# A change to a kernel

A Trainium2 kernel in raw Bass. Each change is traced through the code before it is run; then its result is given, and at the end why.

## The inputs

From the reference program:

~~~python
D_MODEL = 1024
BATCH = 1
SEQ = 1024
DEPTH = 1
DEC_BATCH = 8
DEC_SEQ = 8
PAST_LEN = 8192
PAGE_SIZE = 128
N_META = 16
H_R = 8
HD_R = 64
C_R = H_R * HD_R
D_W_LORA = 64
D_A_LORA = 64
D_G_LORA = 128
P_R = 3 * C_R + D_W_LORA + D_A_LORA + D_G_LORA
LNX_EPS = 64e-5
H_A = 8
H_KV = 4
HD_A = 64
C_A = H_A * HD_A
C_KV = H_KV * HD_A
H_IDX = 8
D_IDX = 64
TOPK_MAX = 256
P_A = C_A + 2 * C_KV + H_IDX * D_IDX + H_IDX + D_IDX
ROPE_THETA = 500000.0
ROT_FRAC = 4
Q_BLOCK = 128
P_G = 2 * D_MODEL
N_IN = P_R + P_A + P_G
D_FF = ((8 * D_MODEL // 3 + 127) // 128) * 128
CONV_W = 3
RMS_EPS = 1e-6
kernel_name = 'hybrid_rwkv7_dsa_step'
~~~

The reference program's inputs, by name, type and shape:

~~~text
x_prompt: float32 [1, 1024, 1024]
x_sample: float32 [8, 8, 1024]
cache_k: float32 [1, 640, 128, 4, 64]
cache_v: float32 [1, 640, 128, 4, 64]
cache_kidx: float32 [1, 640, 128, 64]
state_rwkv: float32 [1, 8, 8, 64, 64]
state_rwkv_shift: float32 [1, 8, 1792]
state_ffn_conv: float32 [1, 8, 2, 2816]
page_table: int32 [8, 64]
meta_tokens: float32 [16, 1024]
norm1_g: float32 [1, 1024]
w_in: float32 [1, 1024, 5448]
rwkv_mu: float32 [1, 1792]
rwkv_w0: float32 [1, 512]
rwkv_w_w2: float32 [1, 64, 512]
rwkv_a0: float32 [1, 512]
rwkv_w_a2: float32 [1, 64, 512]
rwkv_w_g2: float32 [1, 128, 512]
rwkv_k_k: float32 [1, 512]
rwkv_k_a: float32 [1, 512]
rwkv_r_k: float32 [1, 8, 64]
rwkv_lnx_g: float32 [1, 512]
rwkv_lnx_b: float32 [1, 512]
w_br_rwkv: float32 [1, 512, 1024]
w_br_attn: float32 [1, 512, 1024]
w_out: float32 [1, 1024, 1024]
norm2_g: float32 [1, 1024]
w_up: float32 [1, 1024, 5632]
conv_w: float32 [1, 3, 2816]
conv_b: float32 [1, 2816]
w_down: float32 [1, 2816, 1024]
final_norm_g: float32 [1024]
~~~

## The kernel

This version passes the check below. Parts that the changes do not touch are left out, as marked.

~~~python
import concourse.bass as bass
from concourse import mybir
from contextlib import ExitStack
F32 = mybir.dt.float32
I32 = mybir.dt.int32
U32 = mybir.dt.uint32
ALU = mybir.AluOpType
ACT = mybir.ActivationFunctionType
AX = mybir.AxisListType
D = 1024
KD = D // 128
N_META, SEQ = 16, 1024
TP = N_META + SEQ
NSEQ, QS = 8, 8
TS = NSEQ * QS
R = TP + TS
# ... lines 17 to 19 left out
HD = 64
P_R, P_A = 1792, 1608
# ... lines 22 to 27 left out
def norm(nc, ctx, K, tag, x, gain, xT, ident, ahead=()):
    with ExitStack() as sc:
# ... lines 30 to 32 left out
        ss = sc.enter_context(nc.sbuf_tensor(f"{tag}_ss", [128, NB], F32))
# ... lines 34 to 38 left out
        g_in, summed, rooted, scaled, turned, stored = (
            nc.alloc_semaphore(name=f"{tag}_{n}")
            for n in ("g_in", "summed", "rooted", "scaled", "turned", "stored"))
        with nc.Block() as block:
            @block.sync
            def _(sp):
                sp.dma_start(g[:, :], gain.rearrange("(k p) -> p k", p=128),
                             allow_slow_non_contiguous=True).then_inc(g_in, 16)
                for b, (r, n) in enumerate(BLOCKS):
# ... lines 48 to 50 left out
                    if 2 <= b and ahead:
                        dst, src, arrived = ahead[b - 2]
# ... lines 53 to 92 left out
def dsa_project(nc, W, w_loaded, cos, sin, xT, ident, T, k_out, v_out, ki_out, S):
    NC4 = P_A // 4
    with ExitStack() as sc:
# ... lines 96 to 100 left out
        PG = sc.enter_context(nc.psum_tensor("pa_PG", [128, 4, 512], F32))
        PT = sc.enter_context(nc.psum_tensor("pa_PT", [128, 12, 128], F32))
        written = [nc.alloc_semaphore(name=f"pa_written{i}") for i in range(2)]
        cs_in, gemm_done, copied, roped, turned, stored, spilled = (
            nc.alloc_semaphore(name=f"pa_{n}")
# ... lines 106 to 187 left out
CH = 64
COLS = [(0, 368), (368, 368), (736, 368)]
def prompt_and_project(nc, I, T, xT, ya_dram, PM_dram, shift_out, gates, ident):
# ... lines 191 to 194 left out
    with ExitStack() as sc:
        sc.enter_context(nc.cleanup_on_exit())
        def sb(name, shape, dt=F32):
            return sc.enter_context(nc.sbuf_tensor(f"dp_{name}", shape, dt))
# ... lines 199 to 210 left out
        W = sb("W", [128, 2, KD, 256])
# ... lines 212 to 224 left out
        (small_in, later_in, dotted, rectified, weighted, masked, scored, peaked, expd, tiled, untiled, summed,
         normed, placed, zeroed, product, copied, mixed, sent) = (nc.alloc_semaphore(name=f"dp_{n}") for n in names)
        w_in, gate_out, pm_out, ya_out = (
            [nc.alloc_semaphore(name=f"dp_{n}{i}") for i in range(2)] for n in ("w_in", "gate_out", "pm_out", "ya_out"))
# ... lines 229 to 247 left out
        with nc.Block() as block:
# ... lines 249 to 390 left out
            def _(act):
                fill = iter(range(NU))
                def evacuate(u):
# ... lines 394 to 404 left out
                    act.wait_ge(product, u + 1)
# ... lines 406 to 426 left out
                def attention(j):
                    i, n, m = QB[j]
                    tiles = tiles0[j]
                    for h in range(8):
                        u = 8 * j + h
                        act.wait_ge(peaked, u + 1)
                        act.activation(P[0:n, u % 2, 0:m], P[0:n, u % 2, 0:m], ACT.Exp,
                                       bias=npeak[0:n, u % 2:u % 2 + 1], scale=HD ** -0.5,
                                       accum_out=den[0:n, j % 2, h:h + 1])
                        act.drain().then_inc(expd, 1)
                        if u >= 2:
                            act.wait_ge(summed, u - 1)
# ... lines 439 to 461 left out
                act.wait_ge(small_in, 32)
# ... lines 463 to 473 left out
            def _(pool):
# ... lines 475 to 477 left out
                pool.wait_ge(small_in, 32)
# ... lines 479 to 497 left out
            def _(dve):
# ... lines 499 to 536 left out
                def peak_of(j, h):
# ... lines 538 to 540 left out
                    if u >= 2:
                        dve.wait_ge(summed, u - 1)
                    dve.tensor_tensor_reduce(out=P[0:n, u % 2, 0:m], in0=PSC[0:n, 0:m], in1=MASK[0:n, 0:m],
                                             scale=1.0, scalar=-3.4e38, op0=ALU.add, op1=ALU.max,
# ... lines 545 to 549 left out
                def normalise(j):
                    i, n, m = QB[j]
                    dn = den[0:n, j % 2, :]
                    dve.wait_ge(summed, 8 * j + 8)
# ... lines 554 to 561 left out
                    dve.drain().then_inc(normed, 1)
# ... lines 563 to 580 left out
def sample_scores(nc, S, I, SC, ident):
    with ExitStack() as sc:
        sc.enter_context(nc.cleanup_on_exit())
        def sb(name, shape, dt=F32):
            return sc.enter_context(nc.sbuf_tensor(f"ss_{name}", shape, dt))
# ... lines 586 to 598 left out
        PK = sc.enter_context(nc.psum_tensor("ss_PK", [128, 2, 4, 128], F32))
        PS = sc.enter_context(nc.psum_tensor("ss_PS", [128, 2, 512], F32))
        PW = sc.enter_context(nc.psum_tensor("ss_PW", [16, 2, 512], F32))
        small_in, q_in, zeroed, ready, idx_ready, woven, turned, evacuated, dotted, rectified, weighted, \
            placed, sent = (
                nc.alloc_semaphore(name=f"ss_{n}") for n in (
                    "small_in", "q_in", "zeroed", "ready", "idx_ready", "woven", "turned", "evacuated",
                    "dotted", "rectified", "weighted", "placed", "sent"))
        kx_in = [nc.alloc_semaphore(name=f"ss_kx_in{i}") for i in range(2)]
        with nc.Block() as block:
            @block.sync
            def _(sp):
                for dst, src in ((pt[:, :], I["pt_half"]), (half[:, :], I["half"]), (KIT[:, :], S["kiT"]),
                                 (sel[:, :], I["sel16"])):
                    sp.dma_start(dst, src).then_inc(small_in, 16)
                wi = S["wi"].rearrange("(p s q) h -> s h q p", s=2, q=8)
                for s in range(2):
                    for h in range(8):
                        sp.dma_start(wcol[16 * h + 8 * s:16 * h + 8 * s + 8, :], wi[s, h],
                                     allow_slow_non_contiguous=True).then_inc(small_in, 16)
# ... lines 619 to 643 left out
            def _(act):
                def weave(p):
                    for s in range(2):
# ... lines 647 to 649 left out
                        act.activation(KXI[:, :, s, :], KX[:, s, :].rearrange("p (o d) -> p o d", d=HD),
                                       ACT.Copy).then_inc(woven, 1)
# ... lines 652 to 663 left out
            def _(pe):
                pe.wait_ge(q_in, 16 * 16)
                pe.wait_ge(ready, 1)
                for g in range(4 * NCH + 2):
# ... lines 668 to 687 left out
                    if g >= 2:
# ... lines 689 to 693 left out
                        pe.matmul(PW[:, e % 2, 0:w], WB[:, e // NCH, :], RL[:, e % 2, 0:w],
                                  start=True, stop=True).then_inc(weighted, 1)
            @block.vector
            def _(dve):
                dve.wait_ge(small_in, 16 * 20)
                dve.tensor_scalar(idx[:, :], pt[:, :], 2.0, half[:, 0:1], ALU.mult, ALU.add)
# ... lines 700 to 703 left out
                def place(e):
# ... lines 705 to 708 left out
                    if c < 16:
                        dve.tensor_copy(
                            SC16[:, 0:PAST].rearrange("q (l o) -> q o l", o=64)[:, 4 * c:4 * c + 4, :],
                            PW[:, e % 2, :].rearrange("q (o l) -> q o l", o=4)).then_inc(placed, 1)
                    else:
                        dve.tensor_copy(SC16[:, PAST:PAST + QS], PW[:, e % 2, 0:QS]).then_inc(placed, 1)
                for g in range(4 * NCH):
                    p, c = g // NCH, g % NCH
                    if g >= 2:
                        dve.wait_ge(dotted, g - 1)
                    if c < 16:
                        dve.wait_ge(turned, 16 * p + c + 1)
                        dve.tensor_copy(KTC[:, g % 2, :],
                                        PK[:, g % 2].rearrange("p o l -> p (o l)")).then_inc(evacuated, 1)
                    else:
                        for s in range(2):
                            b = 2 * p + s
                            last = dve.tensor_copy(KTC[64 * s:64 * s + 64, g % 2, 0:QS],
                                                   KIT[64 * s:64 * s + 64, 8 * b:8 * b + 8])
                        last.then_inc(evacuated, 1)
                    if g >= 3:
                        place(g - 3)
# ... lines 731 to 897 stand in the diff
        def sb(name, shape, dt=F32):
            return sc.enter_context(nc.sbuf_tensor(f"rc_{name}", shape, dt))
        XP = sb("XP", [128, 5, 4, CH])
        masks = sb("masks", [128, 18, CH])
        RM, MV, RN, BK = (sb(n, [128, 3, 4, 128]) for n in ("RM", "MV", "RN", "BK"))
        Z2 = sb("Z2", [128, 3, 4, CH])
        ZT2, Q2 = (sb(n, [128, 2, 4, CH]) for n in ("ZT2", "Q2"))
        W1, WT, U = (sb(n, [128, 4, CH]) for n in ("W1", "WT", "U"))
        ST = sb("ST", [128, 4, CH])
        SS = sb("SS", [128, 4, NSEQ, CH])
        big, big2 = (sb(n, [128, NSEQ, CH]) for n in ("big", "big2"))
        seqm = sb("seqm", [128, NSEQ])
        lng = sb("lng", [128, 4])
        pairs = sb("pairs", [128, 128])
        hsum = sb("hsum", [128, 4, 8])
        hback = sb("hback", [8, 4, 128])
        var = sb("var", [8, 3, 368])
        SQ = sb("SQ", [128, 2, 368])
        YN = sb("YN", [128, 2, 368])
        A0, A1, B0, B1, G0, G1, C0, C1 = (
            sc.enter_context(nc.psum_tensor(f"rc_P{i}", [128, 512], F32)) for i in range(8))
        AA, BB, GG = (A0, A1), (B0, B1), (G0, G1)
        names = ("small_in", "started", "padded", "gram", "g_dve", "g_act", "w1_done", "w1_read", "wt_read", "u_done",
                 "u_read", "y_done", "y_read", "s_done", "s_read", "spread", "sent", "ss_in", "mean_done", "centred",
                 "squared", "var_done", "var_read", "deviated", "rooted", "back_done", "gated", "yr_ready")
        (small_in, started, padded, gram, g_dve, g_act, w1_done, w1_read, wt_read, u_done, u_read, y_done, y_read,
         s_done, s_read, spread, sent, ss_in, mean_done, centred, squared, var_done, var_read, deviated, rooted, back_done,
         gated, yr_ready) = (nc.alloc_semaphore(name=f"rc_{n}") for n in names)
        z_ready, q_done, q_read, t_done, t_read, z_done = (
            [nc.alloc_semaphore(name=f"rc_{n}{i}") for i in range(2)]
# ... lines 928 to 937 left out
        before = lambda c: sum(levels(x) for x in range(c % 2, c, 2))
# ... lines 939 to 941 left out
        def rows(c, g, i, p):
            if c == SHORT:
                return XP[g, i, p, :]
            src = (PM[g, p], PM[g, 12 + p], F["B"][g, p], PM[g, 4 + p], PM[g, 8 + p])[i]
# ... lines 946 to 951 left out
        with nc.Block() as block:
            @block.sync
            def _(sp):
                for dst, src in ((masks[:, :, :], I["masks"]), (seqm[:, :], I["seqm"]),
                                 (lng[:, :], I["lng"]), (pairs[:, :], I["ones_pair"]),
                                 (hsum[:, :, :], I["hsum"]), (hback[:, :, :], I["hback"])):
                    sp.dma_start(dst, src).then_inc(small_in, 16)
# ... lines 959 to 963 left out
                for j, (c, w) in enumerate(COLS):
                    sp.wait_ge(yr_ready, j + 1)
                    sp.dma_start(yr_dram[:, :, c:c + w], F["G"][:, :, c:c + w]).then_inc(sent, 16)
# ... lines 967 to 978 left out
            def _(pe):
# ... lines 980 to 988 left out
                def gram_b(n):
# ... lines 990 to 993 left out
                    each(G0, of(n, BE), both(n), 128, 0, 128).then_inc(gram, 1)
                def gram_t(n):
# ... lines 996 to 998 left out
                    each(G1, of(n, VV), eye, CH, CH, 128).then_inc(gram, 1)
                def gram_k(n):
                    pe.wait_ge(g_dve, 3 * n + 1)
                    each(G0, of(n, KK), both(n), 128, 0, 128).then_inc(gram, 1)
                def rows_bk(n):
                    pe.wait_ge(g_dve, 3 * n + 2)
                    each(G1, of(n, BE), eye, CH, 0, 128)
                    each(G1, of(n, KK), eye, CH, CH, 128).then_inc(gram, 1)
# ... lines 1007 to 1048 left out
                def chain_u(c):
                    pe.wait_ge(w1_read, c + 1)
                    pe.wait_ge(z_ready[c % 2], readied(c) + levels(c) + 1)
                    each(C0, lambda g, p: Z2[g, c % 3, p, :], lambda g, p: W1[g, p, :]).then_inc(u_done, 1)
# ... lines 1053 to 1094 left out
                def back(j):
                    c, w = COLS[j]
                    pe.wait_ge(rooted, j + 1)
                    for p in range(4):
# ... lines 1099 to 1101 left out
                        pe.matmul((C0, C1, G0, G1)[p][:, 0:w], hback[:, p, :], var[:, j, 0:w],
                                  start=True, stop=True).then_inc(back_done, 1)
                pe.wait_ge(small_in, 16 * 6)
# ... lines 1105 to 1145 left out
                for j, (c, w) in enumerate(COLS):
# ... lines 1147 to 1154 left out
                    for p in range(4):
                        pe.wait_ge(squared, 4 * j + p + 1)
# ... lines 1157 to 1161 left out
            def _(act):
                def copy_t(n, l):
                    s = n % 2
                    act.wait_ge(t_done[s], before(n) + l + 1)
                    act.activation(ZT2[:, s], half(BB[s]), ACT.Copy).then_inc(t_read[s], 1)
                for c in range(-2, NCK):
# ... lines 1168 to 1170 left out
                    if 0 <= c < SAMPLE:
                        act.wait_ge(w1_done, c + 1)
                        act.activation(W1[:, :, :], half(C0), ACT.Copy).then_inc(w1_read, 1)
                    if c == SAMPLE:
                        act.wait_ge(w1_done, c + 1)
                        act.activation(WT[:, :, :], half(C0), ACT.Copy).then_inc(wt_read, 1)
                        act.wait_ge(w1_done, c + 2)
                        act.activation(W1[:, :, :], half(C0), ACT.Copy).then_inc(w1_read, 1)
                    if ahead:
                        copy_t(x, 2)
                    if c >= 0:
                        act.wait_ge(u_done, c + 1)
                        act.activation(U[:, :, :], half(C0), ACT.Copy).then_inc(u_read, 1)
                    if new:
                        copy_t(n, 0)
                    if c >= 0:
                        r, w = row0(c), width(c)
                        act.wait_ge(y_done, c + 1)
                        act.activation(YR[:, :, r:r + w], half(C1)[:, :, 0:w], ACT.Copy).then_inc(y_read, 1)
# ... lines 1190 to 1195 left out
                    if new:
                        act.wait_ge(gram, 4 * n + 4)
                        act.activation(BK[:, n % 3], halves(G1), ACT.Copy).then_inc(g_act, 1)
                for u, (j, p) in enumerate(UNITS):
# ... lines 1200 to 1203 left out
                    act.activation(SQ[:, u % 2, 0:w], YR[:, p, c:c + w], ACT.Square).then_inc(squared, 1)
                    if p == 3:
                        act.wait_ge(var_read, j + 1)
                        act.activation(var[:, j, 0:w], var[:, j, 0:w], ACT.Sqrt).then_inc(deviated, 1)
            @block.vector
            def _(dve):
# ... lines 1210 to 1220 left out
                def gram_t(n):
                    dve.wait_ge(gram, 4 * n + 2)
                    dve.tensor_tensor(MV[:, n % 3], halves(G1), two(kind(n, 2)), ALU.mult).then_inc(g_dve, 1)
                def gram_k(n):
                    dve.wait_ge(gram, 4 * n + 3)
                    dve.tensor_tensor(RN[:, n % 3], halves(G0), two(kind(n, 4)), ALU.mult).then_inc(g_dve, 1)
# ... lines 1227 to 1286 left out
                    dve.scalar_tensor_tensor(z, z, lng[:, p:p + 1], F["RKK"][:, p, c:c + w], ALU.mult, ALU.add)
                    dve.drain()
                    dve.tensor_tensor(F["G"][:, p, c:c + w], z, F["G"][:, p, c:c + w], ALU.mult)
# ... lines 1290 to 1339 left out
def tail(nc, I, S, SC_dram, gates, yr_dram, ya_dram, v_out, conv_out, y, ident):
    W = 368
    PW = TP - 2 * W
    HALF_F = NF // 2
    with ExitStack() as sc:
        sc.enter_context(nc.cleanup_on_exit())
        def sb(name, shape, dt=F32):
            return sc.enter_context(nc.sbuf_tensor(f"tl_{name}", shape, dt))
        Z = sb("Z", [128, 16 * 1024])
# ... lines 1349 to 1352 left out
        VB, IB, keep, key, hit0, hit1 = (slot256(i) for i in range(6))
        K2, PG2, H2a, H2b, ROW2 = (Z[:, 6152 + 128 * i:6280 + 128 * i] for i in range(5))
        YT = Z[:, 8192:11136].rearrange("p (j k n) -> p j k n", j=2, k=4)
        G = Z[:, 11136:12608].rearrange("p (i n) -> p i n", i=4)
# ... lines 1357 to 1366 left out
        SQ = sb("SQ", [128, 2, W])
# ... lines 1368 to 1374 left out
        ones = sb("ones", [128, 128])
# ... lines 1376 to 1395 left out
        R0, R1, R2, PSUM_S, K0, K1, PSS, PY = (
            sc.enter_context(nc.psum_tensor(f"tl_P{i}", [128, 512], F32)) for i in range(8))
# ... lines 1398 to 1404 left out
        (small_in, sc_in, list_in, late_in, yr_in, ya_in, zeroed, branched, merged, projected, x1_done, squared,
# ... lines 1406 to 1408 left out
         g_ready) = (
             nc.alloc_semaphore(name=f"tl_{n}") for n in names)
        freed = [nc.alloc_semaphore(name=f"tl_freed{i}") for i in range(3)]
        wm_in, g_in, xr_in, wu_in, wd_in, kv_in, y_out = (
            [nc.alloc_semaphore(name=f"tl_{n}{i}") for i in range(k)]
# ... lines 1414 to 1427 left out
        with nc.Block() as block:
            @block.sync
            def _(sp):
                def load_wm(i):
# ... lines 1432 to 1438 left out
                    src = I["wb"][:, m] if m < KD else I["wo"][:, m - KD]
# ... lines 1440 to 1510 left out
            def _(pe):
# ... lines 1512 to 1516 left out
                def sums(i):
                    pe.wait_ge(squared, i + 1)
                    t = i % KD
                    if t == 0 and i:
                        pe.wait_ge(rooted, i // KD)
                    pe.matmul(PSUM_S[:, 0:W], ones[:, :], SQ[:, i % 2, :], start=t == 0,
                              stop=t == KD - 1).then_inc(sq_used, 1)
# ... lines 1524 to 1554 left out
                def rows(g):
# ... lines 1556 to 1691 left out
            def _(act):
# ... lines 1693 to 1697 left out
                def root(n):
# ... lines 1699 to 1701 left out
                    act.activation(RS[:, :], PSUM_S[:, 0:W], ACT.Sqrt, bias=eps[:, 0:1],
                                   scale=1.0 / D).then_inc(rooted, 1)
                def rows(g):
# ... lines 1705 to 1755 left out
                def slot(s):
# ... lines 1757 to 1763 left out
                    if s >= 2 and s % 2 == 0 and s < 34:
# ... lines 1765 to 1768 left out
                        act.activation(P[:, h % 2, :], PSS[0:32, 0:NK], ACT.Exp, bias=st[:, h % 2, 1:2],
                                       scale=HD ** -0.5, accum_out=st[:, h % 2, 2:3])
# ... lines 1771 to 1815 left out
            def _(pool):
# ... lines 1817 to 1838 left out
                for n in range(TS):
                    if n >= 16 and n % 4 == 0:
                        pool.wait_ge(summed, n // 4 - 3)
# ... lines 1842 to 1847 left out
            def _(dve):
# ... lines 1849 to 1892 left out
                def scale(n):
                    dve.wait_ge(rooted, n + 1)
                    dve.reciprocal(RS[:, :], RS[:, :])
                    dve.drain()
                    if n and n % 2 == 0:
                        dve.wait_ge(turned, 3 * n)
                    for t in range(KD):
                        dve.scalar_tensor_tensor(XN[:, t, :], X1[:, t, :], gains[:, n % 2, t:t + 1], RS[:, :],
                                                 ALU.mult, ALU.mult).then_inc(xn_done, 1)
# ... lines 1902 to 1968 left out
                def slot(s):
# ... lines 1970 to 1980 left out
                    if s >= 2 and s % 2 == 0 and s < 34:
# ... lines 1982 to 1986 left out
                        dve.drain().then_inc(normed, 1)
                def finish(s):
                    h = (s - 4) // 2
                    r = 4 * h
                    dve.wait_ge(summed, h + 1)
# ... lines 1992 to 1997 left out
                dve.wait_ge(small_in, 32)
# ... lines 1999 to 2049 left out
def program(nc, I, O, stop=99):
    ctx = ExitStack()
    with ctx:
        def sb(name, shape, dt=F32):
            return ctx.enter_context(nc.sbuf_tensor(name, shape, dt))
# ... lines 2055 to 2057 left out
        S = {"qT": scratch("qT", (128, 4, TS)), "qiT": scratch("qiT", (128, 4, TS)),
             "kT": scratch("kT", (128, 2, TS)), "kiT": scratch("kiT", (128, TS)), "wi": scratch("wi", (TS, 8))}
        PM_dram = scratch("PM_dram", (P_R // 128, 128, R))
# ... lines 2061 to 2064 left out
        with ExitStack() as hold:
            def sh(name, shape):
                return hold.enter_context(nc.sbuf_tensor(name, shape, F32))
# ... lines 2068 to 2070 left out
            with ExitStack() as first:
                W = first.enter_context(nc.sbuf_tensor("pa_W", [128, KD, P_A], F32))
                w_loaded = [nc.alloc_semaphore(name=f"pa_w_loaded{k}") for k in range(KD)]
# ... lines 2074 to 2079 left out
        with ExitStack() as hold:
            def sr(name, shape):
                return hold.enter_context(nc.sbuf_tensor(name, shape, F32))
            early = sr("early", [128, 3 * 4 * R])
            F = {n: early[:, 4 * R * i:4 * R * i + 4 * R].rearrange("p (c r) -> p c r", c=4)
                 for i, n in enumerate(("B", "G", "RKK"))}
            PM = sr("PM", [128, 16, R])
            F["A"] = PM[:, 12:16]
            PL = sr("PL", [128, 4, 25])
            with ExitStack() as lowrank:
                PML = lowrank.enter_context(nc.sbuf_tensor("PML", [128, 2, R], F32))
# ... lines 2091 to 2093 left out
def copy(nc, t, o, name):
    with nc.cleanup_on_exit():
        d = nc.alloc_semaphore(name=name)
# ... lines 2097 to 2101 left out
def shape_constants():
    import numpy as np
    f = np.float32
    half = HD // 8
    inv = f(500000.0) ** (-np.arange(half, dtype=f) / half)
    pos = np.concatenate([np.arange(TP), np.tile(PAST + np.arange(QS), NSEQ)]).astype(f)
    angle = pos[:, None] * inv.astype(f)[None, :]
    def by_block(a):
        out = np.zeros((NB * 128, half), f)
        out[:R] = a
        return out.reshape(NB, 128, half).transpose(1, 0, 2)
    p = np.arange(128)
    h, s, q = p // 16, p // 8 % 2, p % 8
    expand = np.zeros((NSEQ, QS, NSEQ, QS, 8), f)
    for b in range(NSEQ):
        for i in range(QS):
            expand[b, i, b, i, :] = 1
    row = p % 64
    S1, T1 = row[:, None], np.arange(CH)[None, :]
    beside = lambda b: (S1 // b % 2 == 0) & (T1 // b == S1 // b + 1)
    seq = S1 // QS == T1 // QS
    upper, lower, upto, full = S1 < T1, S1 > T1, S1 <= T1, S1 >= 0 * T1
    masks = [upto, beside(1), lower, full, upto, upper,
             upto & seq, beside(1), lower & seq, full, upto & seq, upper & seq]
    masks += [beside(2 ** l) for l in range(1, 6)] + [S1 == T1]
    of_pair = (p[:, None] // 64 + 2 * np.arange(4)[None, :])[:, :, None] == np.arange(8)
    keep = np.ones(R, f)
    keep[0:TP:CH] = 0
    keep[TP:R:QS] = 0
    return {
        "cos": by_block(np.cos(angle)), "sin": by_block(np.sin(angle)), "ident": np.eye(128, dtype=f),
        "half": (p % 2).astype(f)[:, None], "sel16": ((s * 8 + q)[:, None] == np.arange(16)).astype(f),
        "late": np.where(np.arange(QS)[None, :] > (p % QS)[:, None], f(LOW), f(0)),
        "expand4": expand.reshape(TS, 16, 32), "ones_all": np.ones((128, 128), f),
        "own": (np.arange(TS)[:, None] // QS == np.arange(NSEQ)).astype(f),
# ... lines 2137 to 2142 stand in the diff
    }
def laid_out(a):
    import numpy as np
    col = lambda v, n: v.reshape(n, 128).T
    pt = a["page_table"]
    tiled = lambda w: w.reshape(-1, 128, w.shape[1]).transpose(1, 0, 2)
    dsa = a["w_in"][0][:, P_R:P_R + P_A]
    q = dsa[:, 0:512].reshape(D, 2, 2, 2, HD).transpose(0, 1, 3, 2, 4).reshape(D, 512)
    dsa = np.concatenate([q, dsa[:, 512:768], dsa[:, 1024:1536], dsa[:, 1544:1608], dsa[:, 768:1024],
                          dsa[:, 1536:1544]], 1)
    tiles = lambda w: w.reshape(-1, 128, w.shape[1] // 128, 128).transpose(1, 2, 0, 3)
    attn = a["w_br_attn"][0].reshape(2, 2, 2, HD, D).transpose(0, 2, 1, 3, 4).reshape(512, D)
    wb = np.stack([tiles(a["w_br_rwkv"][0]), tiles(attn)], 2)
    wu = np.stack([tiles(a["w_up"][0][:, :DFF]), tiles(a["w_up"][0][:, DFF:])], 3)
    x = np.concatenate([a["meta_tokens"], a["x_prompt"][0], a["x_sample"].reshape(TS, D)])
    vecs = [a[n][0].reshape(-1) for n in ("rwkv_w0", "rwkv_a0", "rwkv_k_k", "rwkv_k_a", "rwkv_r_k")]
    return {
        "x": x,
        "norm1_g": a["norm1_g"][0], "gains": np.stack([col(a["norm2_g"][0], 8), col(a["final_norm_g"], 8)], 1),
        "w_rw": np.concatenate([tiled(a["w_in"][0][:, c:c + 256])[:, None] for c in
                                [256 * p for p in range(7)] + [P_R + P_A + 256 * p for p in range(8)]], 1),
        "w_dsa": tiled(dsa), "wb": wb.reshape(128, 8, 1024), "wo": tiles(a["w_out"][0]).reshape(128, 8, 1024),
        "wu": wu.reshape(128, NF, 2048), "wd": tiles(a["w_down"][0]).reshape(128, 8, NF * 128),
        "xt": tiled(x.T),
        "w_w2": a["rwkv_w_w2"][0], "w_a2": a["rwkv_w_a2"][0], "w_g2": a["rwkv_w_g2"][0],
        "cache_kidx": a["cache_kidx"].reshape(NPOOL * 2, PAGE // 2 * HD),
        "cache_kv": np.concatenate([a[n].reshape(NPOOL * PAGE, 256) for n in ("cache_k", "cache_v")], 1),
        "pt_half": pt[:, np.arange(128) // 2].T, "pt_query": np.repeat(pt, QS, 0),
        "mu": col(a["rwkv_mu"][0], 14),
        "shift": a["state_rwkv_shift"][0].reshape(NSEQ, 14, 128).transpose(2, 1, 0),
        "rvec": np.stack([col(v, 4) for v in vecs], 1),
        "lng": col(a["rwkv_lnx_g"][0], 4), "lnb": col(a["rwkv_lnx_b"][0], 4),
        "state": a["state_rwkv"][0].reshape(NSEQ, 4, 2, 64, 64).transpose(2, 4, 1, 0, 3).reshape(128, 4, NSEQ, 64),
        "conv_wb": np.stack([col(a["conv_w"][0, j], NF) for j in range(3)] + [col(a["conv_b"][0], NF)], 1),
        "conv_state": a["state_ffn_conv"][0].reshape(NSEQ, 2, NF, 128).transpose(3, 2, 0, 1),
    }
_OUTS = {"y": (R, D), "k": (R, 256), "v": (R, 256), "ki": (R, 64), "shift": (128, 14, 1 + NSEQ),
         "state_p": (128, 4, 64), "state_s": (128, 4, NSEQ, 64), "conv": (128, NF, 1 + NSEQ, 2)}
def kernel(**inputs):
# ... lines 2182 to 2194 left out
    y, k, v, ki, shift, sp, ss, conv = (np.asarray(got[f"out_{n}"]) for n in _OUTS)
    shift = shift.transpose(2, 1, 0).reshape(1 + NSEQ, P_R)
    sp = sp.reshape(2, 64, 4, 64).transpose(2, 0, 3, 1).reshape(1, 1, 8, 64, 64)
# ... lines 2198 to 2207 left out
~~~

## The check

Each version is built for the chip and then run in the instruction-level simulator with its race detector on. The run must end, and the outputs must be finite and agree with the reference within bounds. A version can fail by a data race, a semaphore race, a deadlock, NaN or inf, wrong values, a read of memory that it has not written, or a refusal by the build. The simulator fills memory that was never written with NaN and refuses most reads of bytes that still belong to an earlier tile.

## Change 1, to the kernel above

~~~diff
--- before.py
+++ after.py
@@ -731,167 +731,197 @@
                 for e in range(4 * NCH - 3, 4 * NCH):
                     place(e)
 def rwkv_factors(nc, I, PM_dram, PM, PML, F, PL):
+    PARTS = [(0, 384), (384, 384), (768, 336)]
+    RESETS = [[(0, 384, CH)], [(384, 768, CH)], [(768, SEQ, CH), (SEQ, TP, TP - SEQ), (TP, R, QS)]]
+    NV = 4 * len(PARTS)
+    RATE = float(2.718281828459045 ** -0.5)
     with ExitStack() as sc:
         sc.enter_context(nc.cleanup_on_exit())
         def sb(name, shape, dt=F32):
             return sc.enter_context(nc.sbuf_tensor(f"rf_{name}", shape, dt))
         vec = sb("vec", [128, 7, 4])
+        minus = sb("minus", [128, 4])
         wa2 = sb("wa2", [128, 512])
         g2 = sb("g2", [128, 512])
         keep = sb("keep", [128, R])
         ones = sb("ones", [128, 128])
-        T1, T2, T3, EE = (sb(f"t{i}", [128, 2, R]) for i in range(4))
-        PA = sc.enter_context(nc.psum_tensor("rf_PA", [128, 3, 512], F32))
-        PB = sc.enter_context(nc.psum_tensor("rf_PB", [128, 3, 512], F32))
-        small_in, squashed, w_done, w_read, a_done, a_read, g_done, g_read, squared, sq_done, rooted, \
-            summed_log, exps, factored, root_done, bonus_done, bonus_read, shifted = (
-                nc.alloc_semaphore(name=f"rf_{n}") for n in (
-                    "small_in", "squashed", "w_done", "w_read", "a_done", "a_read", "g_done", "g_read",
-                    "squared", "sq_done", "rooted", "summed_log", "exps", "factored", "root_done",
-                    "bonus_done", "bonus_read", "shifted"))
-        low_in, k_in, r_in, v_in = (nc.alloc_semaphore(name=f"rf_{n}") for n in ("low_in", "k_in", "r_in", "v_in"))
+        hsum = sb("hsum", [128, 4, 32])
+        hback = sb("hback", [96, 4, 128])
+        inv = sb("inv", [96, 384])
+        SQ, E, T2 = (sb(n, [128, 4, R]) for n in ("SQ", "E", "T2"))
+        W0, W1, A0, A1, G0, G1, PC = (
+            sc.enter_context(nc.psum_tensor(f"rf_P{i}", [128, 512], F32)) for i in range(7))
+        PW, PA, PG = (W0, W1), (A0, A1), (G0, G1)
+        PK, PB = PW, PA
+        names = ("small_in", "low_in", "k_in", "r_in", "v_in", "squashed", "squared", "sq_done", "bounded", "rooted",
+                 "inverted", "w_done", "a_done", "g_done", "back_done", "bonus_done", "w_read", "a_read", "g_read",
+                 "summed", "mapped", "normed", "bonused", "exps", "bonus_read")
+        (small_in, low_in, k_in, r_in, v_in, squashed, squared, sq_done, bounded, rooted, inverted, w_done, a_done,
+         g_done, back_done, bonus_done, w_read, a_read, g_read, summed, mapped, normed, bonused, exps,
+         bonus_read) = (nc.alloc_semaphore(name=f"rf_{n}") for n in names)
+        at = lambda u: (u // 4, u % 4, slice(PARTS[u // 4][0], sum(PARTS[u // 4])), PARTS[u // 4][1])
         with nc.Block() as block:
             @block.sync
             def _(sp):
-                for dst, src in ((vec[:, 0:4, :], I["rvec"][:, 0:4, :]), (vec[:, 5, :], I["rvec"][:, 4, :]),
-                                 (wa2[0:64, :], I["w_w2"]), (wa2[64:128, :], I["w_a2"]), (g2[:, :], I["w_g2"]),
-                                 (keep[:, :], I["keep"]), (ones[:, :], I["ones_pair"]),
-                                 (vec[:, 6, :], I["lnb"])):
+                rows = PM_dram.rearrange("t p n -> p t n")
+                sp.dma_start(PML[:, :, :], rows[:, 12:14]).then_inc(low_in, 16)
+                for dst, src in ((wa2[0:64, :], I["w_w2"]), (wa2[64:128, :], I["w_a2"]),
+                                 (vec[:, 0:4, :], I["rvec"][:, 0:4, :])):
                     sp.dma_start(dst, src).then_inc(small_in, 16)
-                for i in range(2):
-                    sp.dma_start(PML[:, i], PM_dram[12 + i]).then_inc(low_in, 16)
-                for c in range(4):
-                    sp.dma_start(PM[:, 4 + c], PM_dram[4 + c]).then_inc(k_in, 16)
-                    sp.wait_ge(k_in, 16 * c + 16)
-                for c in range(4):
-                    sp.dma_start(PM[:, c], PM_dram[c]).then_inc(r_in, 16)
-                    sp.wait_ge(r_in, 16 * c + 16)
-                for c in range(4):
-                    sp.dma_start(PM[:, 8 + c], PM_dram[8 + c]).then_inc(v_in, 16)
-            def product(pe, out, lhsT, rhs):
-                for j, (c, w) in enumerate(COLS):
-                    last = pe.matmul(out[:, j, 0:w], lhsT, rhs[:, c:c + w], start=True, stop=True)
-                return last
+                sp.dma_start(PM[:, 4:8], rows[:, 4:8]).then_inc(k_in, 16)
+                for dst, src in ((vec[:, 5, :], I["rvec"][:, 4, :]), (vec[:, 6, :], I["lnb"]), (g2[:, :], I["w_g2"]),
+                                 (hsum[:, :, :], I["hsum32"]), (hback[:, :, :], I["hback32"]),
+                                 (keep[:, :], I["keep"]), (ones[:, :], I["ones_pair"])):
+                    sp.dma_start(dst, src).then_inc(small_in, 16)
+                sp.dma_start(PM[:, 0:4], rows[:, 0:4]).then_inc(r_in, 16)
+                sp.dma_start(PM[:, 8:12], rows[:, 8:12]).then_inc(v_in, 16)
             @block.tensor
             def _(pe):
-                pe.wait_ge(small_in, 16 * 8)
+                def bonus(u):
+                    j, c, cols, w = at(u)
+                    pe.wait_ge(bonused, u + 1)
+                    if u >= 2:
+                        pe.wait_ge(bonus_read, u - 1)
+                    pe.matmul(PB[u % 2][:, 0:w], ones[:, :], F["RKK"][:, c, cols], start=True,
+                              stop=True).then_inc(bonus_done, 1)
+                pe.wait_ge(small_in, 16 * 10)
                 pe.wait_ge(squashed, 1)
-                for c in range(4):
-                    ch = slice(128 * c, 128 * c + 128)
-                    if c >= 1:
-                        pe.wait_ge(g_read, c)
-                    product(pe, PA, wa2[0:64, ch], PML[0:64, 0]).then_inc(w_done, 1)
-                    if c >= 1:
-                        pe.wait_ge(rooted, c)
-                    product(pe, PB, wa2[64:128, ch], PML[64:128, 0]).then_inc(a_done, 1)
-                    pe.wait_ge(w_read, c + 1)
-                    product(pe, PA, g2[:, ch], PML[:, 1]).then_inc(g_done, 1)
-                    pe.wait_ge(a_read, c + 1)
-                    pe.wait_ge(squared, c + 1)
-                    product(pe, PB, ones[:, :], T1[:, c % 2]).then_inc(sq_done, 1)
-                for c in range(4):
-                    pe.wait_ge(factored, c + 1)
-                    if c == 0:
-                        pe.wait_ge(g_read, 4)
-                    elif c == 1:
-                        pe.wait_ge(rooted, 4)
-                    else:
-                        pe.wait_ge(bonus_read, c - 1)
-                    product(pe, (PA, PB)[c % 2], ones[:, :], F["RKK"][:, c]).then_inc(bonus_done, 1)
-            def evac(act, out, ps, func, bias=0.0, scale=1.0):
-                for j, (c, w) in enumerate(COLS):
-                    last = act.activation(out[:, c:c + w], ps[:, j, 0:w], func, bias=bias, scale=scale)
-                return last
+                for u in range(NV):
+                    j, c, cols, w = at(u)
+                    if u >= 2:
+                        pe.wait_ge(w_read, u - 1)
+                    pe.matmul(PW[u % 2][:, 0:w], wa2[0:64, 128 * c:128 * c + 128], PML[0:64, 0, cols], start=True,
+                              stop=True).then_inc(w_done, 1)
+                for j, (x, w) in enumerate(PARTS):
+                    for c in range(4):
+                        pe.wait_ge(squared, c + 1)
+                        last = pe.matmul(PC[32 * j:32 * j + 32, 0:w], hsum[:, c, :], SQ[:, c, x:x + w],
+                                         start=c == 0, stop=c == 3)
+                last.then_inc(sq_done, 1)
+                for u in range(NV):
+                    j, c, cols, w = at(u)
+                    if u >= 2:
+                        pe.wait_ge(a_read, u - 1)
+                    pe.matmul(PA[u % 2][:, 0:w], wa2[64:128, 128 * c:128 * c + 128], PML[64:128, 0, cols], start=True,
+                              stop=True).then_inc(a_done, 1)
+                pe.wait_ge(w_read, NV)
+                pe.wait_ge(a_read, NV)
+                pe.wait_ge(inverted, 1)
+                for u in range(NV):
+                    j, c, cols, w = at(u)
+                    if u >= 2:
+                        pe.wait_ge(normed, u - 1)
+                    pe.matmul(PK[u % 2][:, 0:w], hback[32 * j:32 * j + 32, c, :], inv[32 * j:32 * j + 32, 0:w],
+                              start=True, stop=True).then_inc(back_done, 1)
+                    if u >= 2:
+                        pe.wait_ge(g_read, u - 1)
+                    pe.matmul(PG[u % 2][:, 0:w], g2[:, 128 * c:128 * c + 128], PML[:, 1, cols], start=True,
+                              stop=True).then_inc(g_done, 1)
+                    if u >= 2:
+                        bonus(u - 2)
+                bonus(NV - 2)
+                bonus(NV - 1)
             @block.scalar
             def _(act):
-                act.wait_ge(small_in, 16 * 8)
-                act.wait_ge(low_in, 32)
+                def shift(u):
+                    j, c, cols, w = at(u)
+                    act.wait_ge(bonus_read, u + 1)
+                    act.activation(F["RKK"][:, c, cols], F["RKK"][:, c, cols], ACT.Identity, bias=vec[:, 6, c:c + 1])
+                act.wait_ge(low_in, 16)
                 act.activation(PML[0:64, 0, :], PML[0:64, 0, :], ACT.Tanh)
                 act.activation(PML[:, 1, :], PML[:, 1, :], ACT.Sigmoid)
                 act.drain().then_inc(squashed, 1)
-                def maps(c):
-                    act.wait_ge(w_done, c + 1)
-                    if c >= 2:
-                        act.wait_ge(factored, c - 1)
-                    evac(act, EE[:, c % 2], PA, ACT.Sigmoid, bias=vec[:, 0, c:c + 1]).then_inc(w_read, 1)
-                    act.wait_ge(a_done, c + 1)
-                    evac(act, F["B"][:, c], PB, ACT.Sigmoid, bias=vec[:, 1, c:c + 1]).then_inc(a_read, 1)
-                    act.wait_ge(k_in, 16 * c + 16)
-                    act.activation(T1[:, c % 2], PM[:, 4 + c, :], ACT.Square,
-                                   scale=vec[:, 2, c:c + 1]).then_inc(squared, 1)
-                    act.wait_ge(g_done, c + 1)
-                    evac(act, F["G"][:, c], PA, ACT.Copy).then_inc(g_read, 1)
-                maps(0)
+                act.wait_ge(small_in, 16 * 10)
+                for u in range(NV):
+                    j, c, cols, w = at(u)
+                    act.wait_ge(w_done, u + 1)
+                    act.activation(E[:, c, cols], PW[u % 2][:, 0:w], ACT.Sigmoid,
+                                   bias=vec[:, 0, c:c + 1]).then_inc(w_read, 1)
+                act.wait_ge(k_in, 16)
                 for c in range(4):
-                    if c + 1 < 4:
-                        maps(c + 1)
-                    t1, t2, t3, E = (t[:, c % 2] for t in (T1, T2, T3, EE))
-                    act.wait_ge(rooted, c + 1)
-                    act.activation(t1, t1, ACT.Sqrt).then_inc(root_done, 1)
-                    act.wait_ge(summed_log, c + 1)
-                    act.activation(E, t2, ACT.Exp)
-                    act.activation(t2, t2, ACT.Exp, scale=-1.0)
-                    act.activation(t3, t3, ACT.Exp)
+                    act.activation(SQ[:, c], PM[:, 4 + c, :], ACT.Square, scale=vec[:, 2, c:c + 1]).then_inc(squared, 1)
+                for u in range(NV):
+                    j, c, cols, w = at(u)
+                    act.wait_ge(a_done, u + 1)
+                    act.activation(F["B"][:, c, cols], PA[u % 2][:, 0:w], ACT.Sigmoid,
+                                   bias=vec[:, 1, c:c + 1]).then_inc(a_read, 1)
+                act.wait_ge(bounded, 1)
+                act.activation(inv[:, :], inv[:, :], ACT.Sqrt).then_inc(rooted, 1)
+                act.drain()
+                for u in range(NV):
+                    j, c, cols, w = at(u)
+                    act.activation(F["RKK"][:, c, cols], F["B"][:, c, cols], ACT.Identity, bias=vec[:, 4, c:c + 1],
+                                   scale=vec[:, 3, c:c + 1]).then_inc(mapped, 1)
+                    act.wait_ge(summed, u + 1)
+                    act.activation(E[:, c, cols], T2[:, c, cols], ACT.Exp, scale=-RATE)
+                    act.activation(T2[:, c, cols], T2[:, c, cols], ACT.Exp, scale=RATE)
                     act.drain().then_inc(exps, 1)
-                for c in range(4):
-                    act.wait_ge(bonus_read, c + 1)
-                    act.activation(F["RKK"][:, c], F["RKK"][:, c], ACT.Identity,
-                                   bias=vec[:, 6, c:c + 1]).then_inc(shifted, 1)
+                    act.wait_ge(g_done, u + 1)
+                    act.activation(F["G"][:, c, cols], PG[u % 2][:, 0:w], ACT.Copy).then_inc(g_read, 1)
+                    if u >= 4:
+                        shift(u - 4)
+                for u in range(NV - 4, NV):
+                    shift(u)
             @block.vector
             def _(dve):
-                dve.wait_ge(small_in, 16 * 8)
+                def scale(u):
+                    j, c, cols, w = at(u)
+                    A, B, r, k = F["A"][:, c], F["B"][:, c, cols], PM[:, c, cols], PM[:, 4 + c, cols]
+                    dve.wait_ge(exps, u + 1)
+                    for lo, hi, q in RESETS[j]:
+                        a, e = (t[:, lo:hi].rearrange("p (n q) -> p n q", q=q) for t in (A, E[:, c]))
+                        dve.tensor_tensor(a[:, :, 1:q], a[:, :, 1:q], e[:, :, 0:q - 1], ALU.mult)
+                    dve.tensor_tensor(B, B, T2[:, c, cols], ALU.mult)
+                    dve.tensor_tensor(k, k, T2[:, c, cols], ALU.mult)
+                    dve.tensor_tensor(r, r, E[:, c, cols], ALU.mult)
+                def value(u):
+                    j, c, cols, w = at(u)
+                    dve.wait_ge(bonus_done, u + 1)
+                    dve.tensor_tensor(F["RKK"][:, c, cols], PB[u % 2][:, 0:w], PM[:, 8 + c, cols], ALU.mult)
+                    dve.drain().then_inc(bonus_read, 1)
+                dve.wait_ge(small_in, 16 * 10)
                 dve.tensor_scalar(vec[:, 4, :], vec[:, 3, :], -1.0, 1.0, ALU.mult, ALU.add)
+                dve.tensor_scalar(minus[:, :], vec[:, 2, :], -1.0, None, ALU.mult)
                 dve.drain()
-                def sums(c):
-                    t1, t2, t3, E = (t[:, c % 2] for t in (T1, T2, T3, EE))
-                    dve.wait_ge(sq_done, c + 1)
-                    for j, (s, w) in enumerate(COLS):
-                        dve.tensor_scalar(t1[:, s:s + w], PB[:, j, 0:w], 1e-24, None, ALU.max)
-                    dve.drain().then_inc(rooted, 1)
-                    dve.wait_ge(squared, c + 1)
-                    dve.tensor_scalar(F["A"][:, c], PM[:, 4 + c], vec[:, 2, c:c + 1], None, ALU.mult)
-                    dve.wait_ge(w_read, c + 1)
-                    dve.tensor_scalar(E, E, -float(2.718281828459045 ** -0.5), None, ALU.mult)
-                    dve.drain()
-                    dve.tensor_tensor_scan(t2, keep[:, :], E, 0.0, ALU.mult, ALU.add)
-                    dve.drain()
-                    dve.tensor_tensor(t3, t2, E, ALU.subtract)
-                    dve.drain().then_inc(summed_log, 1)
-                sums(0)
-                for c in range(4):
-                    if c + 1 < 4:
-                        sums(c + 1)
-                    r, k, B, A = PM[:, c], PM[:, 4 + c], F["B"][:, c], F["A"][:, c]
-                    t1, t2, t3, E = (t[:, c % 2] for t in (T1, T2, T3, EE))
-                    dve.wait_ge(root_done, c + 1)
-                    dve.wait_ge(r_in, 16 * c + 16)
-                    dve.reciprocal(t1, t1)
-                    dve.wait_ge(a_read, c + 1)
-                    kf = F["RKK"][:, c]
-                    dve.tensor_scalar(kf, B, vec[:, 3, c:c + 1], vec[:, 4, c:c + 1], ALU.mult, ALU.add)
-                    dve.drain()
-                    dve.tensor_tensor(A, A, t1, ALU.mult)
+                for u in range(NV):
+                    j, c, cols, w = at(u)
+                    dve.wait_ge(w_read, u + 1)
+                    dve.tensor_tensor_scan(T2[:, c, cols], keep[:, cols], E[:, c, cols], 0.0, ALU.mult, ALU.add)
+                    dve.drain().then_inc(summed, 1)
+                dve.wait_ge(sq_done, 1)
+                dve.tensor_scalar(inv[:, 0:PARTS[2][1]], PC[0:96, 0:PARTS[2][1]], 1e-24, None, ALU.max)
+                dve.tensor_scalar(inv[0:64, PARTS[2][1]:384], PC[0:64, PARTS[2][1]:384], 1e-24, None, ALU.max)
+                dve.memset(inv[64:96, PARTS[2][1]:384], 1.0)
+                dve.drain().then_inc(bounded, 1)
+                dve.wait_ge(rooted, 1)
+                dve.reciprocal(inv[:, :], inv[:, :])
+                dve.drain().then_inc(inverted, 1)
+                dve.wait_ge(k_in, 16)
+                dve.wait_ge(r_in, 16)
+                for u in range(NV):
+                    j, c, cols, w = at(u)
+                    A, B = F["A"][:, c, cols], F["B"][:, c, cols]
+                    r, k, kf = PM[:, c, cols], PM[:, 4 + c, cols], F["RKK"][:, c, cols]
+                    dve.wait_ge(back_done, u + 1)
+                    dve.scalar_tensor_tensor(A, k, minus[:, c:c + 1], PK[u % 2][:, 0:w], ALU.mult, ALU.mult)
+                    dve.drain().then_inc(normed, 1)
+                    dve.scalar_tensor_tensor(B, B, -1.0, A, ALU.mult, ALU.mult)
+                    dve.wait_ge(mapped, u + 1)
                     dve.tensor_tensor(k, k, kf, ALU.mult)
                     dve.drain()
-                    dve.tensor_tensor(B, B, A, ALU.mult)
                     dve.scalar_tensor_tensor(kf, r, vec[:, 5, c:c + 1], k, ALU.mult, ALU.mult)
-                    dve.drain()
-                    dve.wait_ge(exps, c + 1)
-                    dve.scalar_tensor_tensor(A, A, -1.0, t3, ALU.mult, ALU.mult)
-                    dve.tensor_tensor(B, B, t2, ALU.mult)
-                    dve.tensor_tensor(k, k, t2, ALU.mult)
-                    dve.tensor_tensor(r, r, E, ALU.mult)
-                    dve.tensor_copy(PL[:, c, 0:16], E[:, CH - 1:SEQ:CH])
-                    dve.tensor_copy(PL[:, c, 16:17], E[:, TP - 1:TP])
-                    dve.tensor_copy(PL[:, c, 17:25], E[:, TP + QS - 1:R:QS])
-                    dve.drain().then_inc(factored, 1)
-                dve.wait_ge(v_in, 64)
+                    dve.drain().then_inc(bonused, 1)
+                    scale(u)
+                    if u == 2:
+                        dve.wait_ge(v_in, 16)
+                    if u >= 2:
+                        value(u - 2)
                 for c in range(4):
-                    dve.wait_ge(bonus_done, c + 1)
-                    for j, (s, w) in enumerate(COLS):
-                        last = dve.tensor_tensor(F["RKK"][:, c, s:s + w], (PA, PB)[c % 2][:, j, 0:w],
-                                                 PM[:, 8 + c, s:s + w], ALU.mult)
-                    last.then_inc(bonus_read, 1)
+                    dve.tensor_copy(PL[:, c, 0:16], E[:, c, CH - 1:SEQ:CH])
+                    dve.tensor_copy(PL[:, c, 16:17], E[:, c, TP - 1:TP])
+                    dve.tensor_copy(PL[:, c, 17:25], E[:, c, TP + QS - 1:R:QS])
+                value(NV - 2)
+                value(NV - 1)
 def rwkv_chunks(nc, I, PM, F, PL, s_out, ss_out, yr_dram, ident):
     with ExitStack() as sc:
         sc.enter_context(nc.cleanup_on_exit())
@@ -2137,6 +2167,8 @@
         "masks": np.stack(masks, 1).astype(f),
         "seqm": (row[:, None] // QS == np.arange(NSEQ)).astype(f),
         "ones_pair": (p[:, None] // 64 == p[None, :] // 64).astype(f),
+        "hsum32": np.concatenate([of_pair, np.zeros((128, 4, 24))], 2).astype(f),
+        "hback32": np.tile(np.concatenate([of_pair, np.zeros((128, 4, 24))], 2).transpose(2, 1, 0), (3, 1, 1)).astype(f),
         "hsum": of_pair.astype(f), "hback": of_pair.transpose(2, 1, 0).astype(f),
         "keep": np.tile(keep, (128, 1)),
         "later": (p[None, :] > p[:, None]).astype(f),
~~~

### Trace

1. The diff, hunk by hunk.
- Hunk 1, set-up of `rwkv_factors`: columns split as `PARTS` 384/384/336, units u = 0..11 with `j = u // 4`, `c = u % 4`. New SBUF `minus`, `hsum`, `hback`, `inv`, and `SQ, E, T2` at [128, 4, R]. Seven one-bank PSUM tensors; `PK` aliases `PW`, `PB` aliases `PA`.
- Sync: `low_in`, `k_in`, `r_in`, `v_in` one DMA each; `small_in` ten DMAs.
- PE: w loop, sums into `PC`, a loop, then back/g/bonus.
- ACT: the `kf` map moves here from DVE; two Exp instead of three.
- DVE: scans per part, `inv`, new `scale` and `value`.
- Hunk 2: constants `hsum32` [128, 4, 32] and `hback32` [96, 4, 128].

2. DMA semaphores. `small_in` takes 3 + 7 = 10 DMAs, total 160, and all three engines wait on `16 * 10`, the full count. The other four carry one DMA and are waited at 16. No partial count is waited on. `I["hsum32"]` depends on input declarations in lines left out.

3. Space per partition, R = 1104, one row 4416 B. Held outside: `early` 52992, `PM` 70656, `PL` 400, `PML` 8832, sum 132880. Inside: `SQ, E, T2` 52992, `keep` 4416, `wa2` and `g2` 4096, `ones` 512, `hsum` 512, `hback` 2048, `inv` 1536, `vec` and `minus` 128, sum 66240. Total 199120 B against about 208 KiB = 212992 B, leaving 13.8 KB. `ident` and other tensors of `program` are in lines left out. PSUM takes 7 of 8 banks.

4. The w loop. PE writes `PW[u % 2]` after `w_read >= u - 1`; ACT reads it after `w_done >= u + 1`. For u = 2, bank W0 waits for `w_read >= 1`, the read of u = 0; for u = 11, W1 waits for 10, the read of u = 9. DVE scans `E` after `w_read >= u + 1`. Parts start at columns 0, 384, 768, multiples of 64 below TP, where `keep` is 0, so the initial 0.0 loses no carry.

5. The `PC` sums. Group j writes partitions 32j..32j+31 with `start=c == 0`. The Trainium skill, PSUM — Partial Sum Buffer, states that groups in different quadrants of one bank are independent and that matmuls complete in program order, so `sq_done` on the last one covers all twelve. Group 2 writes columns 0:336 only; DVE reads `PC[0:96, 0:336]` and `PC[0:64, 336:384]`, both written, and memsets `inv[64:96, 336:384]`. All of `inv` is defined before Sqrt. Rows 8..31 become 1e-24, root 1e-12, reciprocal 1e12, finite, and meet zero rows of `hback32`.

6. Aliased banks. Does `PK` overwrite `PW` or `PB` overwrite `PA` too soon? `pe.wait_ge(w_read, NV)` and `pe.wait_ge(a_read, NV)` stand before the loop. Successive back matmuls use row groups 0, 32, 64, but reuse of a bank waits on `normed >= u - 1`, which follows `back_done`. `lhsT` and `rhs` both start at partition 32j. `bonus(u)` waits on `bonus_read >= u - 1`; `value(u)` reads the bank after `bonus_done >= u + 1`.

7. Deadlock. PE trip 2 needs `normed >= 1`, `g_read >= 1`, `bonused >= 1`, all from trip 0 of DVE and ACT. DVE trip 2 ends in `value(0)`, needing `bonus(0)` from PE trip 2. ACT trip 4 runs `shift(0)`, needing `value(0)`, which needs only `exps >= 3`. PE trip 4 runs `bonus(2)`, needing `bonus_read >= 1`. At the end `bonus(10)` needs 9, from `value(8)` in DVE trip 10; `bonus(11)` needs 10, from trip 11. Before the loop, ACT waits `bounded`, which follows twelve scans and `sq_done`, both fed by earlier ACT work. No cycle forms.

8. ACT overwrites `E` with Exp after `summed >= u + 1`, the drain behind the scan that read it. `Exp(E <- T2)` then `Exp(T2 <- T2)` is read then write with no drain; the version before the change, which passes the check, has the same undrained pair on `t2`. The `F["B"]` read follows `act.drain()` after Sqrt.

9. `vec[:, 4, :]`. DVE writes it, followed by a drain without increment; ACT now reads it as `bias`. The chain closes it: DVE's later `drain().then_inc(bounded, 1)` is met by `act.wait_ge(bounded, 1)` before the first `mapped` activation.

10. `F["B"][:, c, cols]` in the last loop. ACT reads it in `act.activation(F["RKK"][:, c, cols], F["B"][:, c, cols], ACT.Identity, ...).then_inc(mapped, 1)`. DVE overwrites it in `dve.scalar_tensor_tensor(B, B, -1.0, A, ALU.mult, ALU.mult)`, and `dve.wait_ge(mapped, u + 1)` stands on the line after that write. Does an earlier wait order the two?
- Trip 0: DVE has waited on `rooted >= 1`, `k_in`, `r_in`, `back_done >= 1`. `rooted` is incremented by the Sqrt, before ACT's read of B. The back matmul 0 waits on `w_read`, `a_read`, `inverted`. `a_read` covers the Sigmoid write of B, not the later read. No wait reaches `mapped` 1.
- Trip 1: DVE has seen `mapped >= 1` and `exps >= 1`, both from ACT trip 0. `back_done >= 2` adds nothing. ACT's read for u = 1 comes after `exps` 1 and the g copy.
- Trip 5: `back_done >= 6` follows `g_read >= 3` and `normed >= 4`; DVE knows `exps >= 5`, ACT trip 4. ACT trip 5 is not covered.
- Trip 11: the latest known ACT point is `exps >= 11`, trip 10.
On every trip the ACT read and the DVE write of the same bytes are unordered. ACT also stalls on `g_done >= 1` at the end of its trip 0, before its read in trip 1. The old code did this read on DVE, with a drain before `B` was multiplied. This is a cross-engine write-after-read race on SBUF.

11. Remaining DVE neighbours. `A` is drained before use; `bonused`'s drain separates the writes of `B`, `k` from `scale`. `scale` writes `r` after that drain. `value(u)` overwrites `RKK` after `bonus_done`; `shift` waits on `bonus_read`. `k` is overwritten after `sq_done`, which follows the squares.

12. Values. `E = exp(-RATE·cumsum)` and `T2 = exp(+RATE·cumsum)` match the old pair. `A = -k·k_k·inv`, and `B·(-1)·A` restores the sign. The old `t3` at t equals `E` at t − 1 within a chunk and 1 at a reset, which `RESETS` reproduces: 6 × 64, 6 × 64, then 4 × 64, 1 × 16, 8 × 8.

13. Weighing. Counts, banks, space on the printed lines and arithmetic close. The one open fault is step 10: no semaphore path from ACT's read of `F["B"]` to DVE's overwrite exists on any schedule, starting at u = 0. Wrong `kf` values would follow only afterwards. The forecast is that the race detector stops the run there with a data race.

Verdict before the run: it fails with a data race (chance of passing: 5 in 100).

### Result

The version failed with a data race.

~~~text
RaceCondition: Single-core race (core 0)
WRITE(early) without proper synchronization with prior op READ(early) which is Activation instruction #628, but this WRITE is only synchronized with Activation instructions through #627.
Prior Instruction I-8271 : ACT Activation out=[dt.float32@early_set+8832:[[13248, 128], [1, 384]]] in=[dt.float32@early_set:[[13248, 128], [1, 384]], dt.float32@rf_vec_set+16:[[28, 128], [1, 1]], dt.float32@rf_vec_set+12:[[28, 128], [1, 1]], 0] func=ActivationFunctionType.Identity  update:S[rf_mapped]++1
Current Instruction I-8434 : DVE TensorScalarPtr out=[dt.float32@early_set:[[13248, 128], [1, 384]]] in=[dt.float32@early_set:[[13248, 128], [1, 384]], -1, dt.float32@PM_set+13248:[[17664, 128], [1, 384]]] op0=AluOpType.mult reverse0=False op1=AluOpType.mult reverse1=False apply_transpose=False is_tensor_scalar_addr=False is_scalar_tensor_tensor=True is_tensor_tensor_scan=False negate_second_output=False 
~~~

## Trying a fix

Step 10, trip 0, is this fault: I-8271 is the `mapped` activation reading columns 0:384 of `F["B"]`, I-8434 the in-place `B` product. Activation #628 is that read, #627 the last one ordered. The existing `mapped` wait must precede the write.

~~~diff
--- before.py
+++ after.py
@@ -906,6 +906,6 @@
                     dve.scalar_tensor_tensor(A, k, minus[:, c:c + 1], PK[u % 2][:, 0:w], ALU.mult, ALU.mult)
                     dve.drain().then_inc(normed, 1)
+                    dve.wait_ge(mapped, u + 1)
                     dve.scalar_tensor_tensor(B, B, -1.0, A, ALU.mult, ALU.mult)
-                    dve.wait_ge(mapped, u + 1)
                     dve.tensor_tensor(k, k, kf, ALU.mult)
                     dve.drain()
~~~

`mapped` reaches u + 1 when ACT's read of `B` for unit u completes, so all twelve overwrites now follow it. No signal stands between the swapped lines, so no wait cycle is added, and counts and space are unchanged. The drain before `normed` still makes `A` ready. The remaining risk is a later race or a wrong value that the stop at trip 0 hid; the recount of `scale`, `value` and `shift` finds none. Chance of passing: 88 in 100.

The patched version passed the check.

The run confirms that the wait one line earlier orders ACT's read of `B` before DVE's overwrite, and it finds no second fault; the patched version was not run on a chip. The patch cures the fault on all twelve trips. It gives up the overlap of the `B` product with ACT's map for the same unit. The wait could also stand earlier in the trip, for instance before `dve.wait_ge(back_done, u + 1)`.

## Why change 1 failed

The rule comes from the Trainium skill, Trainium Architecture — The Big Picture: engines run in parallel and are ordered by semaphores, and unsynchronised access to the same memory is a real hazard. Before the change both accesses were on DVE with `dve.drain()` between them. A chip would be exposed too: if DVE wrote first, `kf` would be computed from the already multiplied `B` (not run).

The trace in hindsight. Step 10 decided it, naming the pair and trip 0. A phrase in step 7 is false: `value(0)` "needs only `exps >= 3`"; DVE also passes `back_done >= 3`, `mapped >= 3`, `v_in >= 16` and `bonus_done >= 1` first. None comes from ACT trip 4, so no cycle follows. Steps 2 and 3 rested on left-out lines (the `hsum32` declaration, other tensors of `program`); the build succeeded, which settles both. The patched version keeps the undrained Exp pair of step 8 and the arithmetic of step 12, so the check accepts them.

To carry over. When a read moves to another engine, find the next write of those bytes on any other engine, in place or not. Check that a wait reached only after the read has completed, directly or through a chain of semaphores, stands before that write, not merely before the first use of the reader's output.
